# A change to a kernel

A Trainium2 kernel in Tile. Each change is traced through the code before it is run; then its result is given, and at the end why.

## The inputs

From the reference program:

~~~python
D_MODEL = 1024
BATCH = 1
SEQ = 256
DEPTH = 4
HEAD_DIM = 64
N_HEADS = D_MODEL // HEAD_DIM
SWA_KV_HEADS = max(1, N_HEADS // 8)
N_MIXERS = 3
SB_BLOCK = 128
MOBA_BLOCK = 256
MOBA_TOPK = 3
MOBA_QCHUNK = 16
SWA_WINDOW = 128
ROPE_THETA = 10000.0
D_FF = -(-8 * D_MODEL // (3 * 256)) * 256
EPS = 1e-6
kernel_name = "hybrid_sb_moba_swa_adaln_trunk"
_drawn_inputs = setup_inputs
def setup_inputs(seed: int = 0) -> dict:
    key = jax.random.key(seed)
    ks = jax.random.split(key, 20)
    d = D_MODEL
    hd = N_HEADS * HEAD_DIM
    n_sb, n_moba, n_swa = (DEPTH + 2) // 3, (DEPTH + 1) // 3, DEPTH // 3
    def nrm(k, shape, scale):
        return jax.random.normal(k, shape, jnp.float32) * scale
    return {
        "x": nrm(ks[0], (BATCH, SEQ, d), 1.0),
        "c": nrm(ks[1], (BATCH, d), 1.0),
        "ada_w": nrm(ks[2], (DEPTH, d, 6 * d), 0.5 * d ** -0.5),
        "ada_b": nrm(ks[3], (DEPTH, 6 * d), 0.02),
        "norm_gain": 1.0 + nrm(ks[4], (DEPTH, 2, d), 0.02),
        "ffn_w_gate": nrm(ks[5], (DEPTH, d, D_FF), d ** -0.5),
        "ffn_w_up": nrm(ks[6], (DEPTH, d, D_FF), d ** -0.5),
        "ffn_w_down": nrm(ks[7], (DEPTH, D_FF, d), D_FF ** -0.5),
        "sb_w_in": nrm(ks[8], (n_sb, d, 3 * hd), d ** -0.5),
        "sb_w_out": nrm(ks[9], (n_sb, hd, d), hd ** -0.5),
        "moba_w_in": nrm(ks[10], (n_moba, d, 3 * hd), d ** -0.5),
        "moba_qk_gain": 1.0 + nrm(ks[11], (n_moba, 2, HEAD_DIM), 0.02),
        "moba_w_out": nrm(ks[12], (n_moba, hd, d), hd ** -0.5),
        "swa_w_in": nrm(ks[13], (n_swa, d, (N_HEADS + 2 * SWA_KV_HEADS) * HEAD_DIM), d ** -0.5),
        "swa_qk_gain": 1.0 + nrm(ks[14], (n_swa, 2, HEAD_DIM), 0.02),
        "swa_sinks": nrm(ks[15], (n_swa, N_HEADS), 0.5),
        "swa_w_out": nrm(ks[16], (n_swa, hd, d), hd ** -0.5),
    }
def setup_inputs(seed=0):
    import zlib
    import numpy as np
    out = dict(_drawn_inputs(seed))
    spreads = {}
    factors = {'norm_gain': 4.028, 'moba_qk_gain': 8.0, 'swa_qk_gain': 8.0, 'swa_sinks': 200.0}
    for name, (base, spread) in spreads.items():
        noise = np.random.default_rng([zlib.crc32(name.encode()), seed]).standard_normal(out[name].shape)
        drawn = base * np.exp(spread * noise) if base else spread * noise
        out[name] = __import__('jax').numpy.asarray(drawn.astype(out[name].dtype))
    for name, factor in factors.items():
        out[name] = (out[name] * factor).astype(out[name].dtype)
    return out
~~~

## The kernel

This version passes the check below.

~~~python
from contextlib import ExitStack
import numpy as np
import concourse.bass as bass
import concourse.tile as tile
from concourse import mybir
from concourse._compat import with_exitstack
F32 = mybir.dt.float32
F32R = mybir.dt.float32r
BF16 = mybir.dt.bfloat16
AF = mybir.ActivationFunctionType
ALU = mybir.AluOpType
AX = mybir.AxisListType
PSUM = bass.MemoryType.PSUM
P = 128
D = 1024
S = 256
KT = D // P
DEPTH = 4
NH = 16
HD = 64
DFF = 2816
FT = DFF // P
EPS = 1e-6
CH = 2048
NEG = -1.0e30
QK_SCALE = HD ** -0.5
LOG_EXP = "natural_log_exp_and_others"
SILU = "silu_and_others"
MIX = [i % 3 for i in range(DEPTH)]
MOD_ORDER = (
    [(c, k) for k in range(KT) for c in (1, 0)]
    + [(2, k) for k in range(KT)]
    + [(c, k) for k in range(KT) for c in (4, 3)]
    + [(5, k) for k in range(KT)]
)
OUT_HELD = 4
ADA_LAG = 200
W_LAG = 30
MIXER_ADA = {3: 20}
LATE = [3, 1000, 1000, 1000]
FFN_ADA = [20, 20, 14, 0]
SX = S + 2
def n_chunks(kind):
    return {0: 4 + 8 + 4, 1: 4 + 8 + 4, 2: 4 + 1 + 4}[kind] + FT + FT // 2
@with_exitstack
def trunk(ctx: ExitStack, tc, wst, ada, xin, cin, small0, small1, masks, qkg, sinks, ropec, out, depth=DEPTH):
    nc = tc.nc
    sb = lambda name, bufs: ctx.enter_context(tc.tile_pool(name=name, bufs=bufs))
    cpool = sb("const", 1)
    rawp = sb("raw", 5)
    hip = sb("whi", 3)
    lop = sb("wlo", 3)
    xpool = sb("x", 1)
    hpool = sb("h", 1)
    apool = sb("act", 22)
    opool = sb("tmp", 2)
    small = sb("small", 2)
    pp = ctx.enter_context(tc.tile_pool(name="ps", bufs=1, space=PSUM))
    PBUFS = {"pj": 1, "wo": 2, "z": 2, "at": 2, "o": 1}
    def ptile(tag):
        return pp.tile([P, 512], F32, tag=tag, name=f"ps_{tag}", bufs=PBUFS[tag])
    def atile(dt, name):
        return apool.tile([P, 512], dt, tag="act", name=name)
    total_w = sum(n_chunks(MIX[l]) for l in range(depth))
    layer_w = [n_chunks(MIX[l]) for l in range(depth)]
    N_ADA = len(MOD_ORDER) // 2
    events = []
    queue = [("a", l, i) for l in range(depth) for i in range(N_ADA)]
    w = 0
    for l in range(depth):
        n_att = layer_w[l] - FT - FT // 2
        done = 0
        if l == 0:
            for i in range(KT):
                events += [queue.pop(0), ("w", w)]
                w += 1
            done = w
        for slots, last in ((n_att - done, (l, MIXER_ADA.get(l, 20))), (FT + FT // 2, (l + 1, FFN_ADA[l]))):
            n_ada = sum(e[1:] < last for e in queue)
            for i in range(slots):
                events.append(("w", w))
                w += 1
                at = lambda i: min(n_ada, max(i * n_ada // slots, min(4, i))) if slots > FT else n_ada * i * (i + LATE[l]) // (slots * (slots + LATE[l]))
                for _ in range(at(i + 1) - at(i)):
                    events.append(queue.pop(0))
    assert not queue
    w_event = {e[1]: n for n, e in enumerate(events) if e[0] == "w"}
    a_event = {(e[1], e[2]): n for n, e in enumerate(events) if e[0] == "a"}
    raws = {}
    split = {}
    mods = {}
    state = {"dma": 0, "prep": 0, "after": {}}
    cact = cpool.tile([P, D], F32, name="cact")
    def follow(a, b):
        tc.add_manual_dep(
            b.ins, a.ins.name,
            mybir.DependencyInfo(mybir.DependencyClass.NoSync, mybir.DependencyReason.DATA),
            reason="table set order",
        )
    def filler(engine, ins):
        if engine in state["after"]:
            follow(state["after"][engine], ins)
    def issue(n):
        while state["dma"] <= min(n, len(events) - 1):
            e = events[state["dma"]]
            t = rawp.tile([P, CH], F32, tag="raw", name="raw")
            src = wst[e[1]] if e[0] == "w" else ada[e[1] * N_ADA + e[2]]
            nc.sync.dma_start(t, src)
            raws[state["dma"]] = t
            state["dma"] += 1
    def mod_at(l, c, k):
        i = MOD_ORDER.index((c, k))
        if not (l == 0 and i < 2 * KT):
            i = MOD_ORDER.index((c, KT - 1))
        prep(a_event[(l, i // 2)])
        return mod_col(l, c, k)
    def mod_col(l, c, k):
        return mods[l][:, c * KT + k : c * KT + k + 1]
    def ada_chunk(l, i, raw):
        if l not in mods:
            mods[l] = small.tile([P, 48], F32, tag="mod", name="mod")
        m = mods[l]
        for j in range(2):
            c, k = MOD_ORDER[2 * i + j]
            filler("v", nc.vector.scalar_tensor_tensor(
                raw[:, j * D : (j + 1) * D], raw[:, j * D : (j + 1) * D], 1.0, cact,
                ALU.mult, ALU.mult, accum_out=mod_col(l, c, k),
            ))
        cks = [MOD_ORDER[2 * i], MOD_ORDER[2 * i + 1]]
        if l == 0 and i < KT:
            k = cks[0][1]
            both = lambda a: a.rearrange("p (c k) -> p c k", c=2)[:, :, k]
            nc.vector.tensor_add(both(m[:, : 2 * KT]), both(m[:, : 2 * KT]), both(adab_sb[:, : 2 * KT]))
            sc = mod_col(l, 1, k)
            nc.vector.scalar_tensor_tensor(sc, sc, 1.0, gain_sb[:, k : k + 1], ALU.add, ALU.mult)
            todo = []
        elif cks[1][1] == KT - 1:
            todo = [(c, 0, KT) for c in sorted({c for c, _ in cks})]
        else:
            todo = []
        for c, k, n in todo:
            sl = slice(c * KT + k, c * KT + k + n)
            bsl = slice(l * 48 + sl.start, l * 48 + sl.stop)
            nc.vector.tensor_add(m[:, sl], m[:, sl], adab_sb[:, bsl])
            if c in (1, 4):
                g0 = (l * 2 + (c == 4)) * KT + k
                nc.vector.scalar_tensor_tensor(
                    m[:, sl], m[:, sl], 1.0, gain_sb[:, g0 : g0 + n], ALU.add, ALU.mult
                )
    def prep(n):
        n = min(n, len(events) - 1)
        while state["prep"] <= n:
            i = state["prep"]
            issue(i)
            e, raw = events[i], raws.pop(i)
            if e[0] == "a":
                with tc.high_priority(-ADA_LAG):
                    ada_chunk(e[1], e[2], raw)
            else:
                hi = hip.tile([P, CH], F32R, tag="hi", name="hi")
                lo = lop.tile([P, CH], F32R, tag="lo", name="lo")
                with tc.high_priority(-W_LAG):
                    H = CH // 2
                    for j in range(2):
                        cols = slice(j * H, (j + 1) * H)
                        filler("s", nc.scalar.copy(hi[:, cols], raw[:, cols]))
                        filler("v", nc.vector.tensor_sub(lo[:, cols], raw[:, cols], hi[:, cols].bitcast(F32)))
                split[e[1]] = (hi, lo)
            state["prep"] += 1
            issue(i + 4)
    def need(wi, ahead=2):
        prep(w_event[min(wi + ahead, total_w - 1)])
        return split[wi]
    crow = cpool.tile([1, D], F32, name="crow")
    nc.sync.dma_start(crow, cin)
    early = cpool.tile([P, DEPTH * 64], F32, name="early")
    nc.sync.dma_start(early, small0)
    adab_sb = early[:, 0 : DEPTH * 48]
    gain_sb = early[:, DEPTH * 48 :]
    xall = xpool.tile([P, KT * S], F32, name="x")
    for i in range(0, KT * S, 512):
        nc.sync.dma_start(xall[:, i : i + 512], xin[:, i : i + 512])
    xT = [xall[:, k * S : (k + 1) * S] for k in range(KT)]
    issue(3)
    ident = cpool.tile([P, P], F32, name="ident")
    identb = cpool.tile([P, P], BF16, name="identb")
    mask_b = cpool.tile([P, 3 * P], BF16, name="maskb")
    causal_b, window_b, strict_b = mask_b[:, 0:P], mask_b[:, 0 : 2 * P], mask_b[:, 2 * P :]
    sink_sb = cpool.tile([P, NH], F32, name="sinks")
    mean_w = cpool.tile([P, P], F32, name="meanw")
    nc.vector.memset(mean_w, 1.0 / D)
    ones = cpool.tile([1, P], F32, name="ones")
    nc.vector.memset(ones, 1.0)
    eps_t = cpool.tile([P, 1], F32, name="eps")
    nc.vector.memset(eps_t, EPS)
    part = None
    for i in range(0, KT * S, 512):
        sq = opool.tile([P, 512], F32, tag="e", name="sq0", bufs=3)
        state["after"]["s"] = nc.scalar.activation(sq, xall[:, i : i + 512], AF.Square)
        if part is not None:
            state["after"]["v"] = nc.vector.tensor_add(sq, sq, part)
        part = sq
    state["after"]["v"] = nc.vector.tensor_add(part[:, :S], part[:, :S], part[:, S:])
    acc = {"p": ptile("at")}
    nc.tensor.matmul(acc["p"][:, :S], mean_w, part[:, :S], start=True, stop=True)
    tables = {"users": [], "load": None}
    for n in range(2):
        ps = ptile("z")
        cols = slice(n * 512, (n + 1) * 512)
        nc.tensor.matmul(ps, ones, crow[:, cols], start=True, stop=True)
        tables["users"].append(nc.scalar.activation(cact[:, cols], ps, AF.Silu))
    def table_set(name):
        tables["load"] = nc.scalar.preload_act_table_set(name)
        for u in tables["users"]:
            follow(u, tables["load"])
        tables["users"] = []
    def uses_table(ins):
        if tables["load"] is not None:
            follow(tables["load"], ins)
        tables["users"].append(ins)
        return ins
    def sumsq(k, on_pe=False):
        sq = opool.tile([P, S], F32, tag="sq", name="sq", bufs=3)
        if k == KT - 1:
            nc.vector.tensor_mul(sq, xT[k], xT[k])
        else:
            nc.scalar.activation(sq, xT[k], AF.Square)
        if on_pe:
            if k == 0:
                acc["p"] = ptile("at")
            acc["m"] = nc.tensor.matmul(acc["p"][:, :S], mean_w, sq, start=k == 0, stop=k == KT - 1)
            return
        if k == 0:
            acc["t"] = sq
        elif k < KT - 1:
            a = opool.tile([P, S], F32, tag="sqa", name="sqa")
            nc.vector.tensor_add(a, acc["t"], sq)
            acc["t"] = a
        if k == KT - 2:
            acc["p"] = ptile("at")
            nc.tensor.matmul(acc["p"][:, :S], mean_w, acc["t"], start=True, stop=False)
        if k == KT - 1:
            acc["m"] = nc.tensor.matmul(acc["p"][:, :S], mean_w, sq, start=False, stop=True)
    hx = {}
    def scaled(l, sub, k):
        c_scale, c_shift = (1, 0) if sub == 0 else (4, 3)
        a, b = mod_at(l, c_scale, k), mod_at(l, c_shift, k)
        hi = hpool.tile([P, SX], F32R, tag=f"hh{k}", name="hxh")
        lo = hpool.tile([P, SX], F32R, tag=f"hl{k}", name="hxl")
        nc.scalar.activation(hi[:, :S], xT[k], AF.Identity, scale=a)
        nc.vector.scalar_tensor_tensor(lo[:, :S], xT[k], a, hi[:, :S].bitcast(F32), ALU.mult, ALU.subtract)
        b2 = b.to_broadcast([P, 2])
        nc.vector.tensor_copy(hi[:, S:], b2)
        nc.vector.tensor_sub(lo[:, S:], b2, hi[:, S:].bitcast(F32))
        hx[k] = (hi, lo)
    def norm(l, sub, wi=None, tags=None):
        c_scale, c_shift = (1, 0) if sub == 0 else (4, 3)
        rstd = opool.tile([P, S], F32, tag="rstd", name="rstd", bufs=1)
        if sub == 0:
            table_set(LOG_EXP)
        uses_table(nc.scalar.activation(rstd, acc["p"][:, :S], AF.Ln, bias=eps_t))
        uses_table(nc.scalar.activation(rstd, rstd, AF.Exp, scale=-0.5))
        if wi is not None:
            whi, wlo = need(wi)
            banks = [ptile(t) for t in tags]
            for k in range(KT):
                for j in range(2):
                    cols = slice(k * S + j * P, k * S + (j + 1) * P)
                    mm3(banks[j][:, :SX], whi[:, cols], wlo[:, cols], *hx[k], k == 0, k == KT - 1)
        hh, hl = [], []
        for k in range(KT):
            t = opool.tile([P, S], F32, tag="ht", name="ht")
            nc.vector.scalar_tensor_tensor(t, xT[k], mod_at(l, c_scale, k), rstd, ALU.mult, ALU.mult)
            hi = hpool.tile([P, SX], F32R, tag=f"hh{k}", name="hh")[:, :S]
            lo = hpool.tile([P, SX], F32R, tag=f"hl{k}", name="hl")[:, :S]
            if k == 0:
                ins_hi = nc.vector.tensor_scalar_add(hi, t, mod_at(l, c_shift, k))
            else:
                ins_hi = nc.scalar.activation(hi, t, AF.Identity, bias=mod_at(l, c_shift, k))
            ins_lo = nc.vector.scalar_tensor_tensor(
                lo, t, mod_at(l, c_shift, k), hi.bitcast(F32), ALU.add, ALU.subtract
            )
            hh.append(hi)
            hl.append(lo)
            last = {"s": ins_hi, "v": ins_lo}
        if sub == 1:
            tables["users"].append(last["s"])
            table_set(SILU)
        state["after"] = {} if (l, sub) == (0, 0) else last
        if wi is None:
            return hh, hl
        shift = small.tile([P, 2], F32, tag="wsh", name="wsh")
        y = opool.tile([P, 512], F32, tag="e", name="wx", bufs=3)
        for j in range(2):
            nc.vector.tensor_mul(y[:, j * S : (j + 1) * S], banks[j][:, :S], rstd)
            nc.vector.tensor_copy(shift[:, j : j + 1], banks[j][:, S : S + 1])
        return hh, hl, [(y[:, j * S : (j + 1) * S], shift[:, j : j + 1]) for j in range(2)]
    def mm3(ps, whi, wlo, ahi, alo, start, stop):
        first = nc.tensor.matmul(ps, whi, ahi, start=start, stop=False, skip_group_check=True)
        nc.tensor.matmul(ps, whi, alo, start=False, stop=False, skip_group_check=True)
        nc.tensor.matmul(ps, wlo, ahi, start=False, stop=stop, skip_group_check=True)
        return first
    def tt3(ps, hhi, hlo, whi, wlo, start, stop):
        nc.tensor.matmul(ps, hhi, whi, start=start, stop=False, skip_group_check=True)
        nc.tensor.matmul(ps, hhi, wlo, start=False, stop=False, skip_group_check=True)
        nc.tensor.matmul(ps, hlo, whi, start=False, stop=stop, skip_group_check=True)
    def residual(l, c_gate, dt, ps):
        nc.vector.scalar_tensor_tensor(xT[dt], ps, mod_at(l, c_gate, dt), xT[dt], ALU.mult, ALU.add)
        sumsq(dt, c_gate == 2)
        scaled(*((l, 1) if c_gate == 2 else (l + 1, 0)), dt)
    def wide_proj(wbase, hh, hl, tags):
        ps = [[ptile(tags[0]), ptile(tags[1])], [ptile(tags[2]), ptile(tags[3])]]
        for c in range(4):
            whi, wlo = need(wbase + c)
            for kk in range(2):
                k = 2 * c + kk
                for j in range(2):
                    tok = slice(j * P, (j + 1) * P)
                    for n in range(2):
                        cols = slice(kk * D + n * 512, kk * D + (n + 1) * 512)
                        tt3(ps[j][n], hh[k][:, tok], hl[k][:, tok], whi[:, cols], wlo[:, cols], k == 0, k == KT - 1)
        return ps
    def half_proj(wbase, hh, hl, tags):
        ps = [ptile(tags[0]), ptile(tags[1])]
        for j in range(2):
            for c in range(2):
                whi, wlo = need(wbase + c, 2 - c)
                tok = slice(j * P, (j + 1) * P)
                for kk in range(4):
                    k = 4 * c + kk
                    cols = slice(kk * 512, (kk + 1) * 512)
                    tt3(ps[j], hh[k][:, tok], hl[k][:, tok], whi[:, cols], wlo[:, cols], k == 0, k == KT - 1)
        return ps
    def quarter_proj(wi, hh, hl, tags):
        ps = [ptile(tags[0]), ptile(tags[1])]
        whi, wlo = need(wi)
        for j in range(2):
            tok = slice(j * P, (j + 1) * P)
            for k in range(KT):
                cols = slice(k * S, (k + 1) * S)
                tt3(ps[j][:, :S], hh[k][:, tok], hl[k][:, tok], whi[:, cols], wlo[:, cols], k == 0, k == KT - 1)
        return ps
    def evac_v(ps):
        v = [[None, None], [None, None]]
        for j in range(2):
            for n in range(2):
                v[j][n] = atile(F32, "v")
                nc.scalar.copy(v[j][n], ps[j][n])
        return v
    def v_of(v, j, h):
        return v[j][h // 8][:, (h % 8) * HD : (h % 8 + 1) * HD]
    oT = {}
    def apply_v(pair, a_tiles, vf):
        po = ptile("o")
        ats = []
        for hh_ in range(2):
            a = a_tiles[hh_]
            pt = ptile("at")
            for b in range(3):
                blk = slice(b * P, (b + 1) * P)
                nc.tensor.transpose(pt[:, blk], a[:, blk], ident)
            at = opool.tile([P, 384], F32, tag="aT", name="aT", bufs=3)
            nc.scalar.copy(at, pt[:, :384])
            ats.append(at)
        for hh_ in range(2):
            h = 2 * pair + hh_
            rows = slice(hh_ * HD, (hh_ + 1) * HD)
            at = ats[hh_]
            nc.tensor.matmul(po[rows, 0:S], vf(1, h), at[:, P : 3 * P], start=True, stop=False, skip_group_check=True)
            last = nc.tensor.matmul(po[rows, 0:P], vf(0, h), at[:, 0:P], start=False, stop=True, skip_group_check=True)
        if pair % 2 == 0:
            oT["hi", pair // 2] = atile(F32R, "oth")
            oT["lo", pair // 2] = atile(F32R, "otl")
        cols = slice((pair % 2) * S, (pair % 2 + 1) * S)
        hi, lo = oT["hi", pair // 2][:, cols], oT["lo", pair // 2][:, cols]
        nc.scalar.copy(hi, po[:, :S])
        nc.vector.tensor_sub(lo, po[:, :S], hi.bitcast(F32))
        return last
    def o_of(part, k):
        return oT[part, k // 2][:, (k % 2) * S : (k % 2 + 1) * S]
    def out_proj(l, wbase, last_step):
        def part(reg, c, j, ks, first=None):
            whi, wlo = need(wbase + c, 3 - c if c < 2 else 2)
            for k in ks:
                cols = slice(k * S + j * P, k * S + (j + 1) * P)
                ins = mm3(reg, whi[:, cols], wlo[:, cols], o_of("hi", k), o_of("lo", k), k == 0 and first is not False, k == KT - 1)
                if first is not None and first is not False:
                    follow(first, ins)
        banks = [ptile("wo"), ptile("wo")]
        regs = [banks[dt // 2][:, (dt % 2) * S : (dt % 2 + 1) * S] for dt in range(4)]
        for k in range(KT - 1):
            for dt in range(2 if k >= OUT_HELD else 4):
                part(regs[dt], dt // 2, dt % 2, (k,), False if dt % 2 else None)
        last = last_step()
        for k in range(OUT_HELD, KT - 1):
            for dt in (2, 3):
                part(regs[dt], 1, dt % 2, (k,), last)
        for dt in range(4):
            part(regs[dt], dt // 2, dt % 2, (KT - 1,))
        for dt in range(4):
            residual(l, 2, dt, regs[dt])
        for dt, tag in zip(range(4, KT), ("pj", "z", "z", "o")):
            reg = ptile(tag)[:, :S]
            part(reg, dt // 2, dt % 2, range(KT), last)
            residual(l, 2, dt, reg)
    def scores(ps, q, k, rows, mask, diag):
        nc.tensor.matmul(ps[:, 0:S], q[rows, 0:P], k[rows, 0:S], start=True, stop=False, skip_group_check=True)
        nc.tensor.matmul(ps[:, S : S + P], q[rows, P:S], k[rows, P:S], start=False, stop=False, skip_group_check=True)
        nc.tensor.matmul(ps[:, 0 : mask.shape[1]], identb, mask, start=False, stop=True, skip_group_check=True)
        nc.tensor.matmul(ps[:, S : S + P], identb, diag, start=False, stop=True, skip_group_check=True)
    def sb_layer(l, wbase):
        qk = {}
        at = {}
        first = l == 0
        if first:
            hh, hl = norm(l, 0)
            late_constants()
        else:
            hh, hl, wx = norm(l, 0, wbase, ("z", "z"))
        def evac_qk(p, ps):
            t = opool.tile([P, 512], F32, tag="qkT", name="qkT", bufs=4)
            nc.scalar.activation(t[:, 0:S], ps[:, 0:S], AF.Copy, scale=QK_SCALE)
            nc.scalar.copy(t[:, S : 2 * S], ps[:, S : 2 * S])
            qk[p] = t
        def front_0():
            pq = [ptile(t) for t in ("pj", "z", "z", "at")]
            pv = [[ptile("wo"), ptile("wo")], [ptile("o"), ptile("at")]]
            for k in range(KT):
                whi, wlo = need(wbase + k)
                for j in range(2):
                    tok = slice(j * P, (j + 1) * P)
                    for n in range(2):
                        cols = slice(n * 512, (n + 1) * 512)
                        tt3(pv[j][n], hh[k][:, tok], hl[k][:, tok], whi[:, cols], wlo[:, cols], k == 0, k == KT - 1)
                for p in range(4):
                    for j in range(2):
                        cols = slice(D + p * S + j * P, D + p * S + (j + 1) * P)
                        mm3(pq[p][:, j * S : (j + 1) * S], whi[:, cols], wlo[:, cols], hh[k], hl[k], k == 0 and j == 0, k == KT - 1)
            for p in range(4):
                evac_qk(p, pq[p])
            return pv
        def front_n():
            (q, qb), (k, kb) = wx
            nc.vector.tensor_scalar_mul(qb, qb, QK_SCALE)
            qk[0] = opool.tile([P, 512], F32, tag="qkT", name="qkT", bufs=4)
            nc.scalar.activation(qk[0][:, 0:S], q, AF.Identity, scale=QK_SCALE, bias=qb)
            nc.scalar.activation(qk[0][:, S : 2 * S], k, AF.Identity, bias=kb)
            return wide_proj(wbase + 1, hh, hl, ("at", "wo", "wo", "o"))
        v = evac_v(front_0() if first else front_n())
        ahead = 4 if first else 1
        open_proj = {}
        def proj(p, j):
            whi, wlo = need(wbase + 4 + p)
            if j == 0:
                open_proj[p] = ptile("pj")
            ps = open_proj[p]
            for k in range(KT):
                cols = slice(k * S + j * P, k * S + (j + 1) * P)
                mm3(ps[:, j * S : (j + 1) * S], whi[:, cols], wlo[:, cols], hh[k], hl[k], k == 0, k == KT - 1)
            if j == 1:
                evac_qk(p, open_proj.pop(p))
        def weights(p):
            t = qk.pop(p)
            tiles = []
            for hd in range(2):
                z = ptile("z")
                scores(z, t[:, 0:S], t[:, S : 2 * S], slice(hd * HD, (hd + 1) * HD), strict_b, strict_b)
                zz = z[:, 0:384]
                e = opool.tile([P, 512], F32, tag="e", name="e", bufs=3)[:, 0:384]
                nc.scalar.activation(e, zz, AF.Abs)
                nc.scalar.activation(e, e, AF.Exp, scale=-1.0)
                nc.scalar.activation(e, e, AF.Ln, bias=1.0)
                a = opool.tile([P, 384], F32, tag="a", name="a", bufs=4)
                nc.scalar.activation(a, zz, AF.Relu)
                for cols in (slice(0, S), slice(S, S + P)):
                    nc.vector.tensor_tensor_scan(a[:, cols], a[:, cols], e[:, cols], 0.0, ALU.add, ALU.add)
                nc.vector.tensor_sub(a, zz, a)
                nc.scalar.activation(a, a, AF.Exp)
                tiles.append(a)
            at[p] = tiles
        def finish(p):
            return apply_v(p, at.pop(p), lambda j, h: v_of(v, j, h))
        halves = [(p, j) for p in range(ahead, 8) for j in range(2)]
        for p in range(8):
            weights(p)
            for _ in range(2 if p == 0 or not first else 1):
                if halves:
                    proj(*halves.pop(0))
            if p:
                finish(p - 1)
        out_proj(l, wbase + 12, lambda: finish(7))
    def rope_tables(which):
        gt = opool.tile([P, 2, HD], F32, tag="qkg", name="qkg", bufs=1)
        nc.sync.dma_start(gt, qkg[which].unsqueeze(0).to_broadcast([P, 2, HD]))
        rc = atile(F32, "ropec")[:, 0 : 4 * HD].rearrange("p (j c d) -> p j c d", j=2, c=2)
        nc.sync.dma_start(rc, ropec)
        tab = atile(F32, "ropet").rearrange("p (j q c d) -> p j q c d", j=2, q=2, c=2)
        hf = HD // 2
        for qk in range(2):
            g = gt[:, qk, :]
            for j in range(2):
                nc.vector.tensor_mul(tab[:, j, qk, 0, :], rc[:, j, 0, :], g)
                nc.vector.tensor_mul(tab[:, j, qk, 1, 0:hf], rc[:, j, 1, 0:hf], g[:, hf:HD])
                nc.vector.tensor_mul(tab[:, j, qk, 1, hf:HD], rc[:, j, 1, hf:HD], g[:, 0:hf])
        return tab
    def rope(src, n, tab, j, qk, rstd):
        hf = HD // 2
        s3 = src.rearrange("p (h d) -> p h d", d=HD)
        sq = opool.tile([P, 512], F32, tag="e", name="rsq", bufs=3)
        sq3 = sq[:, : n * HD].rearrange("p (h d) -> p h d", d=HD)
        nc.scalar.activation(sq[:, : n * HD], src, AF.Square)
        ss = small.tile([P, 8], F32, tag="ss", name="ss")
        nc.vector.tensor_reduce(ss[:, :n], sq3, AX.X, ALU.add)
        y = atile(F32, "roped")
        y3 = y[:, : n * HD].rearrange("p (h d) -> p h d", d=HD)
        cos = tab[:, j, qk, 0, :].unsqueeze(1).to_broadcast([P, n, HD])
        nc.vector.tensor_mul(y3, s3, cos)
        for f in range(2):
            a, b = slice(f * hf, (f + 1) * hf), slice((1 - f) * hf, (2 - f) * hf)
            sn = tab[:, j, qk, 1, a].unsqueeze(1).to_broadcast([P, n, hf])
            nc.vector.tensor_mul(sq3[:, :, a], s3[:, :, b], sn)
        nc.vector.tensor_add(y3, y3, sq3)
        t = small.tile([P, 8], F32, tag="rst", name="rst")
        nc.vector.tensor_scalar(ss[:, :n], ss[:, :n], 1.0 / HD, EPS, ALU.mult, ALU.add)
        nc.scalar.activation(t[:, :n], ss[:, :n], AF.Ln)
        nc.scalar.activation(t[:, :n], t[:, :n], AF.Exp, scale=-0.5)
        u = small.tile([P, 8], F32, tag="rsu", name="rsu")
        nc.vector.tensor_mul(u[:, :n], ss[:, :n], t[:, :n])
        nc.vector.scalar_tensor_tensor(u[:, :n], u[:, :n], -0.5, t[:, :n], ALU.mult, ALU.mult)
        nc.vector.scalar_tensor_tensor(rstd, u[:, :n], 1.5, t[:, :n], ALU.add, ALU.mult)
        return y
    def softmax(p, q, kk, rows_k, qscale, mask, sink):
        tiles = []
        for hd in range(2):
            h = 2 * p + hd
            rows = slice(hd * HD, (hd + 1) * HD)
            z = ptile("z")
            scores(z, q, kk, rows, mask, causal_b)
            mx = small.tile([P, 2], F32, tag="mx", name="mx")
            nc.vector.tensor_reduce(mx[:, 0:1], z[:, 0:S], AX.X, ALU.max)
            nc.vector.tensor_reduce(mx[:, 1:2], z[:, S : S + P], AX.X, ALU.max)
            sc = qscale[:, :, h]
            nb = small.tile([P, 2], F32, tag="nb", name="nb")
            es = None
            if sink is None:
                nc.vector.scalar_tensor_tensor(nb, mx, -1.0, sc, ALU.mult, ALU.mult)
            else:
                nc.vector.tensor_mul(mx, mx, sc)
                nc.vector.tensor_scalar(nb, mx, sink[:, h : h + 1], -1.0, ALU.max, ALU.mult)
                es = small.tile([P, 2], F32, tag="es", name="es")
                nc.scalar.activation(es, nb, AF.Exp, bias=sink[:, h : h + 1])
            a = opool.tile([P, 384], F32, tag="a", name="a", bufs=4)
            sm = small.tile([P, 2], F32, tag="sm", name="sm")
            nc.scalar.activation(a[:, 0:S], z[:, 0:S], AF.Exp, scale=sc[:, 0:1], bias=nb[:, 0:1], accum_out=sm[:, 0:1])
            nc.scalar.activation(a[:, S : S + P], z[:, S : S + P], AF.Exp, scale=sc[:, 1:2], bias=nb[:, 1:2], accum_out=sm[:, 1:2])
            if es is not None:
                nc.vector.tensor_add(sm, sm, es)
            nc.vector.reciprocal(sm, sm)
            nc.vector.tensor_scalar_mul(a[:, 0:S], a[:, 0:S], sm[:, 0:1])
            nc.scalar.activation(a[:, S : S + P], a[:, S : S + P], AF.Identity, scale=sm[:, 1:2])
            tiles.append(a)
        return tiles
    def transposed(srcs):
        pt = ptile("pj")
        for i, s in enumerate(srcs):
            nc.tensor.transpose(pt[:, i * P : (i + 1) * P], s, ident)
        return pt
    def back(wx):
        for y, b in wx:
            nc.scalar.activation(y, y, AF.Identity, bias=b)
        return transposed([y[:, j * P : (j + 1) * P] for j in range(2) for y, _ in wx])
    def moba_layer(l, wbase):
        hh, hl, wx = norm(l, 0, wbase, ("z", "z"))
        wbase += 1
        tab = rope_tables(0)
        qs = small.tile([P, 2, NH], F32, tag="qscale", name="qscale")
        q, k = {}, {}
        def rope_q(n, j, ps):
            r = small.tile([P, 8], F32, tag="rq", name="rq")
            q[j, n] = rope(ps, 8, tab, j, 0, r)
            nc.vector.tensor_scalar_mul(qs[:, j, 8 * n : 8 * n + 8], r, QK_SCALE)
        def rope_k(n, j, ps):
            r = small.tile([P, 8], F32, tag="rk", name="rk")
            y = rope(ps, 8, tab, j, 1, r)
            y3 = y.rearrange("p (h d) -> p h d", d=HD)
            nc.vector.tensor_mul(y3, y3, r.unsqueeze(2).to_broadcast([P, 8, HD]))
            k[j, n] = y
        at = {}
        qkT = {}
        def turn(p):
            n, cols = p // 4, slice((p % 4) * P, (p % 4 + 1) * P)
            pt = transposed([q[0, n][:, cols], q[1, n][:, cols], k[0, n][:, cols], k[1, n][:, cols]])
            qkT[p] = opool.tile([P, 512], F32, tag="qkT", name="qkT", bufs=4)
            nc.scalar.copy(qkT[p], pt)
        def weights(p):
            qk = qkT.pop(p)
            at[p] = softmax(p, qk[:, 0:S], qk[:, S : 2 * S], None, qs, causal_b, None)
        def finish(p):
            return apply_v(p, at.pop(p), v_head)
        def v_head(j, h):
            t, h = (va, h + 4 * j) if h < 4 else (vb[j], h - 4) if h < 12 else (vc, h - 12 + 4 * j)
            return t[:, h * HD : (h + 1) * HD]
        ps = wide_proj(wbase, hh, hl, ("pj", "wo", "wo", "o"))
        for j in range(2):
            rope_k(0, j, ps[j][1])
            rope_q(0, j, ps[j][0])
        va = atile(F32, "v")
        nc.scalar.copy(va, back(wx))
        ps = wide_proj(wbase + 4, hh, hl, ("z", "at", "z", "at"))
        for j in range(2):
            rope_k(1, j, ps[j][1])
            rope_q(1, j, ps[j][0])
        vb = []
        for ps in half_proj(wbase + 8, hh, hl, ("wo", "o")):
            vb.append(atile(F32, "v"))
            nc.scalar.copy(vb[-1], ps)
        vc = atile(F32, "v")
        for j, ps in enumerate(quarter_proj(wbase + 10, hh, hl, ("wo", "pj"))):
            nc.scalar.copy(vc[:, j * S : (j + 1) * S], ps[:, :S])
        for p in range(3):
            turn(p)
        for p in range(8):
            weights(p)
            if p:
                finish(p - 1)
            if p + 3 < 8:
                turn(p + 3)
        out_proj(l, wbase + 11, lambda: finish(7))
    def swa_layer(l, wbase):
        hh, hl, wx = norm(l, 0, wbase, ("z", "z"))
        tab = rope_tables(1)
        qs = small.tile([P, 2, NH], F32, tag="qscale", name="qscale")
        q = {}
        pb = back(wx)
        pkv = [pb[:, j * S : (j + 1) * S] for j in range(2)]
        vt = atile(F32, "vkv")
        kd = []
        for j in range(2):
            nc.scalar.copy(vt[:, j * P : (j + 1) * P], pkv[j][:, P:S])
            r = small.tile([P, 8], F32, tag="rk", name="rk")
            y = rope(pkv[j][:, 0:P], 2, tab, j, 1, r[:, 0:2])
            y3 = y[:, 0:P].rearrange("p (h d) -> p h d", d=HD)
            d = atile(F32, "kdup")
            d4 = d[:, 0:S].rearrange("p (h c d) -> p h c d", h=2, d=HD)
            for c in range(2):
                nc.vector.tensor_mul(d4[:, :, c, :], y3, r[:, 0:2].unsqueeze(2).to_broadcast([P, 2, HD]))
            kd.append(d)
        pt = transposed([kd[0][:, 0:P], kd[1][:, 0:P], kd[0][:, P:S], kd[1][:, P:S]])
        kT = atile(F32, "kTdup")
        nc.scalar.copy(kT, pt)
        def proj_q(n, tags):
            ps = half_proj(wbase + 1 + 2 * n, hh, hl, tags)
            for j in range(2):
                r = small.tile([P, 8], F32, tag="rq", name="rq")
                q[j, n] = rope(ps[j], 8, tab, j, 0, r)
                nc.vector.tensor_scalar_mul(qs[:, j, 8 * n : 8 * n + 8], r, QK_SCALE)
        at = {}
        qT = {}
        def turn(i):
            n = i // 2
            pt = transposed([q[j, n][:, (2 * (i % 2) + c) * P : (2 * (i % 2) + c + 1) * P] for c in range(2) for j in range(2)])
            t = opool.tile([P, 512], F32, tag="qkT", name="qkT", bufs=4)
            nc.scalar.copy(t, pt)
            qT[2 * i], qT[2 * i + 1] = t[:, 0:S], t[:, S : 2 * S]
        def weights(p):
            kk = kT[:, (p // 4) * S : (p // 4 + 1) * S]
            at[p] = softmax(p, qT.pop(p), kk, None, qs, window_b, sink_sb)
        def finish(p):
            return apply_v(p, at.pop(p), lambda j, h: vt[:, j * P + (h // 8) * HD : j * P + (h // 8 + 1) * HD])
        proj_q(0, ("wo", "wo"))
        turn(0)
        turn(1)
        weights(0)
        proj_q(1, ("at", "o"))
        turn(2)
        turn(3)
        for p in range(1, 8):
            weights(p)
            finish(p - 1)
        out_proj(l, wbase + 5, lambda: finish(7))
    def ffn(l, wbase):
        hh, hl, wx = norm(l, 1, wbase, ("wo", "wo"))
        ahi = [atile(F32R, "ahi") for _ in range(FT // 2)]
        alo = [atile(F32R, "alo") for _ in range(FT // 2)]
        tags = ["pj", "z", "z", "at"]
        def split_a(f, s):
            cols = slice((f % 2) * S, (f % 2 + 1) * S)
            hi, lo = ahi[f // 2][:, cols], alo[f // 2][:, cols]
            nc.scalar.copy(hi, s)
            nc.vector.tensor_sub(lo, s, hi.bitcast(F32))
        def evac(f, ps):
            s = opool.tile([P, S], F32, tag="e", name="silu", bufs=3)
            uses_table(nc.scalar.activation(s, ps[:, 0:S], AF.Silu))
            nc.vector.tensor_mul(s, s, ps[:, S : 2 * S])
            split_a(f, s)
        (g, gb), (u, ub) = wx
        uses_table(nc.scalar.activation(g, g, AF.Silu, bias=gb))
        nc.vector.scalar_tensor_tensor(g, u, ub, g, ALU.add, ALU.mult)
        split_a(0, g)
        banks = [ptile(tags[1]), ptile(tags[2])]
        ws = [need(wbase + 1, 1), need(wbase + 2, 0)]
        for k in range(KT):
            for c in range(2):
                for j in range(2):
                    cols = slice(k * S + j * P, k * S + (j + 1) * P)
                    mm3(banks[c][:, j * S : (j + 1) * S], ws[c][0][:, cols], ws[c][1][:, cols], hh[k], hl[k], k == 0 and j == 0, k == KT - 1)
        for c in range(2):
            evac(c + 1, banks[c])
        for f in range(3, FT):
            whi, wlo = need(wbase + f)
            ps = ptile(tags[f % 4])
            for j in range(2):
                for k in range(KT):
                    cols = slice(k * S + j * P, k * S + (j + 1) * P)
                    mm3(ps[:, j * S : (j + 1) * S], whi[:, cols], wlo[:, cols], hh[k], hl[k], k == 0, k == KT - 1)
            evac(f, ps)
        for dt in range(KT):
            ps = ptile("wo")
            for k in range(FT):
                i = dt * FT + k
                whi, wlo = need(wbase + FT + i // 16)
                cols = slice((i % 16) * P, (i % 16 + 1) * P)
                half = slice((k % 2) * S, (k % 2 + 1) * S)
                mm3(ps[:, :S], whi[:, cols], wlo[:, cols], ahi[k // 2][:, half], alo[k // 2][:, half], k == 0, k == FT - 1)
            if l + 1 < depth:
                residual(l, 5, dt, ps[:, :S])
            else:
                nc.vector.scalar_tensor_tensor(xT[dt], ps[:, :S], mod_at(l, 5, dt), xT[dt], ALU.mult, ALU.add)
                nc.sync.dma_start(out[dt], xT[dt])
    def late_constants():
        nc.sync.dma_start(ident, small1)
        mraw = opool.tile([P, 512], F32, tag="qkT", name="mraw", bufs=4)
        nc.sync.dma_start(mraw[:, : 3 * P], masks)
        nc.vector.tensor_copy(identb, ident)
        nc.vector.tensor_copy(mask_b, mraw[:, : 3 * P])
        nc.sync.dma_start(sink_sb, sinks.to_broadcast([P, NH]))
    prep(3)
    wbase = 0
    for l in range(depth):
        (sb_layer, moba_layer, swa_layer)[MIX[l]](l, wbase)
        wbase += layer_w[l] - FT - FT // 2
        ffn(l, wbase)
        wbase += FT + FT // 2
def _k_major(w, ks):
    n = w.shape[1]
    t = w.reshape(-1, ks, P, n).transpose(0, 2, 1, 3)
    return t.reshape(t.shape[0], P, ks * n)
def _weights(inp, depth=DEPTH):
    out = []
    for l in range(depth):
        kind, j = l % 3, l // 3
        pair = lambda w, p: w[:, np.r_[p * P : (p + 1) * P, D + p * P : D + (p + 1) * P]]
        if kind == 0:
            w = inp["sb_w_in"][j]
            if l == 0:
                out += list(_k_major(np.concatenate([w[:, 2 * D :]] + [pair(w, p) for p in range(4)], 1), 1))
            else:
                out += list(_k_major(pair(w, 0), KT)) + list(_k_major(w[:, 2 * D :], 2))
            for p in range(4 if l == 0 else 1, 8):
                out += list(_k_major(pair(w, p), KT))
            wo = inp["sb_w_out"][j]
        elif kind == 1:
            w = inp["moba_w_in"][j]
            out += list(_k_major(w[:, 2 * D : 2 * D + S], KT))
            for n in range(2):
                out += list(_k_major(w[:, np.r_[n * 512 : n * 512 + 512, D + n * 512 : D + n * 512 + 512]], 2))
            out += list(_k_major(w[:, 2 * D + S : 3 * D - S], 4))
            out += list(_k_major(w[:, 3 * D - S :], KT))
            wo = inp["moba_w_out"][j]
        else:
            w = inp["swa_w_in"][j]
            out += list(_k_major(w[:, D:], KT))
            out += list(_k_major(w[:, :512], 4))
            out += list(_k_major(w[:, 512:D], 4))
            wo = inp["swa_w_out"][j]
        for c in range(4):
            out += list(_k_major(wo[:, c * S : (c + 1) * S], KT))
        for f in range(FT):
            gu = np.concatenate([inp[n][l][:, f * P : (f + 1) * P] for n in ("ffn_w_gate", "ffn_w_up")], 1)
            out += list(_k_major(gu, KT))
        dn = inp["ffn_w_down"][l].reshape(FT, P, KT, P).transpose(2, 0, 1, 3).reshape(FT // 2, 16, P, P)
        out += list(dn.transpose(0, 2, 1, 3).reshape(FT // 2, P, CH))
    return np.ascontiguousarray(np.stack(out))
def _arrays(inp, depth=DEPTH):
    arr = {}
    arr["wst"] = _weights(inp, depth)
    aw = []
    for l in range(depth):
        tiles = inp["ada_w"][l].T.reshape(6, KT, P, D)
        for i in range(0, len(MOD_ORDER), 2):
            aw.append(np.concatenate([tiles[MOD_ORDER[i]], tiles[MOD_ORDER[i + 1]]], 1))
    arr["ada"] = np.ascontiguousarray(np.stack(aw))
    arr["xin"] = np.ascontiguousarray(inp["x"][0, ::-1].T.reshape(KT, P, S).transpose(1, 0, 2).reshape(P, KT * S))
    arr["cin"] = np.ascontiguousarray(inp["c"].reshape(1, D))
    adab = inp["ada_b"].reshape(DEPTH * 48, P).T
    gain = inp["norm_gain"].reshape(DEPTH * 2 * KT, P).T
    arr["small0"] = np.ascontiguousarray(np.concatenate([adab, gain], 1))
    arr["qkg"] = np.ascontiguousarray(np.concatenate([inp["moba_qk_gain"], inp["swa_qk_gain"]], 0))
    arr["sinks"] = np.ascontiguousarray(inp["swa_sinks"].reshape(1, NH))
    f32 = np.float32
    inv = f32(1.0) / (f32(10000.0) ** (np.arange(0, HD, 2, dtype=f32) / f32(HD)))
    ang = (np.arange(S, dtype=f32)[::-1, None] * inv[None, :]).astype(f32)
    cos, sin = np.cos(ang).astype(f32), np.sin(ang).astype(f32)
    tab = np.stack([np.concatenate([cos, cos], 1), np.concatenate([-sin, sin], 1)], 1)
    arr["ropec"] = np.ascontiguousarray(tab.reshape(2, P, 2, HD).transpose(1, 0, 2, 3))
    r, c = np.arange(P)[:, None], np.arange(P)[None, :]
    eye = (r == c).astype(f32)
    causal = np.where(c >= r, 0.0, NEG).astype(f32)
    window = np.where(c < r, 0.0, NEG).astype(f32)
    strict = np.where(c > r, 0.0, NEG).astype(f32)
    arr["small1"] = eye
    arr["masks"] = np.concatenate([causal, window, strict], 1)
    return arr
_NAMES = ["wst", "ada", "xin", "cin", "small0", "small1", "masks", "qkg", "sinks", "ropec"]
def kernel(**inputs):
    import concourse.bacc as bacc
    from concourse.bass_utils import run_bass_kernel_spmd
    arrays = _arrays({k: np.asarray(v) for k, v in inputs.items()})
    nc = bacc.Bacc("TRN2", target_bir_lowering=False, num_devices=1)
    args = [
        nc.dram_tensor(n, arrays[n].shape, mybir.dt.from_np(arrays[n].dtype), kind="ExternalInput").ap() for n in _NAMES
    ]
    args.append(nc.dram_tensor("out", (KT, P, S), F32, kind="ExternalOutput").ap())
    with tile.TileContext(nc) as tc:
        trunk(tc, *args)
    r = run_bass_kernel_spmd(nc, [arrays], core_ids=[0])
    got = r.results[0]["out"]
    return np.ascontiguousarray(got.reshape(D, S).T[::-1])[None]
~~~

## The check

Each version is built for the chip and then run in the instruction-level simulator with its race detector on. The run must end, and the outputs must be finite and agree with the reference within bounds. A version can fail by a data race, a semaphore race, a deadlock, NaN or inf, wrong values, a read of memory that it has not written, or a refusal by the build. The simulator fills memory that was never written with NaN and refuses most reads of bytes that still belong to an earlier tile. Tile gives a tile its slot at its first write; tiles of one tag take their slots in the order in which the code first writes them, while other ready work may be reordered; a deadlock over slots is found when the kernel is built.

## Change 1, to the kernel above

~~~diff
--- before.py
+++ after.py
@@ -80,7 +80,7 @@
             for i in range(slots):
                 events.append(("w", w))
                 w += 1
-                at = lambda i: min(n_ada, max(i * n_ada // slots, min(4, i))) if slots > FT else n_ada * i * (i + LATE[l]) // (slots * (slots + LATE[l]))
+                at = lambda i: n_ada * max(0, i - 5) // (slots - 5) if slots > FT else n_ada * i * (i + LATE[l]) // (slots * (slots + LATE[l]))
                 for _ in range(at(i + 1) - at(i)):
                     events.append(queue.pop(0))
     assert not queue
~~~

### Trace

1. The diff has one hunk, inside the `events` builder. The `slots > FT` branch of the lambda `at` changes from `min(n_ada, max(i * n_ada // slots, min(4, i)))` to `n_ada * max(0, i - 5) // (slots - 5)`. It alters where ada chunks sit among weight chunks in `events`. Indirectly this touches tags `raw` (5 bufs), `hi` and `lo` (3 each), and the `mods` columns. No shapes, banks or operands change.

2. Which phases take the branch? Attention slots are 8 for layer 0 (16 minus `done` = 8), then 16, 9 and 16, all below FT = 22. FFN slots are 22 + 11 = 33. So only the FFN phases change. The divisor is 28, and at(0) = 0 and at(33) = n_ada, so every counted chunk is popped and `assert not queue` holds.

3. Counts per FFN phase:
   - Layer 0, last (1,20): 4 left of layer 0 plus 20 gives 24.
   - Layer 1, last (2,20): 24.
   - Layer 2, last (3,14): 4 + 14 = 18.
   - Layer 3, last (4,0): attention takes chunks 14..19 (`MIXER_ADA` 20), so chunks 20..23 remain, 4.

4. Does a chunk now arrive after its reader in layers 0 to 2? The first reader is `residual(l, 5, 0, ...)`. It needs a(l,23), the 4th chunk, through `mod_at(l,5,0)`, and then a(l+1,7), the 12th, through `scaled(l + 1, 0)`. Before it, the down loop for dt = 0 reaches i = 21, so `need(wbase+FT+1)` with ahead 2 preps up to weight offset 25, with at(25) chunks before it.
   - n_ada = 24: 24*20//28 = 17, at least 12.
   - n_ada = 18: 18*20//28 = 12, exactly the 12th.

   Neither forces extra prep. The attention needs of layer l+1, a(l+1,11) and a(l+1,19), are met by the unchanged totals. Closed.

5. Layer 3, n_ada = 4: at(12) = 1, at(19) = 2, at(25) = 80//28 = 2, at(26) = 3, at(32) = 108//28 = 3, at(33) = 4. The four chunks follow weight offsets 11, 18, 25 and 32. a(3,23) is therefore the very last event, after every weight of the kernel. The old formula gave at(4) = 4, so all four followed offsets 0..3.

6. Who needs a(3,23)? The last layer runs `nc.vector.scalar_tensor_tensor(xT[dt], ps[:, :S], mod_at(l, 5, dt), ...)`. For c = 5, `i = MOD_ORDER.index((c, KT - 1))` = 47, so `prep(a_event[(3, 23)])`. The column for dt = 0 is also written by `nc.vector.tensor_add(m[:, sl], ...)` over all eight columns, run only when `cks[1][1] == KT - 1`, that is in chunk 23. The dt = 0 update therefore truly reads data that depends on chunk 23.

7. At dt = 0 the prep pointer has passed offset 25. The forced prep adds weights 26..32 and then the chunk. Can those tiles obtain slots before the dt = 0 update runs? The last events are w28, w29, w30, w31, w32, a(3,23). With 5 `raw` slots, the raw of a(3,23) takes the slot of w28, which is released only after the `hi` copy and `lo` subtraction of w28.

8. `hi` has 3 slots, so w28 takes the slot of w25. The readers of w25 are matmuls with i // 16 = 3, i = 48..63. Since dt = 2 covers i = 44..65, all of them belong to dt = 2.

9. Could dt = 2 run before the dt = 0 update? `ps = ptile("wo")` has 2 bufs: dt 0 takes one bank, dt 1 the other, dt 2 the first again. That bank is released only after the dt = 0 `scalar_tensor_tensor` has read it. So the loop is: dt 0 update, chunk 23, raw slot of w28, `hi` slot of w25, dt 2 matmuls, `wo` bank of dt 0, dt 0 update.

10. Might reordering break the loop? Every edge is a data dependence or a slot release. Tiles of a tag take slots in code order, so chunk 23's raw cannot overtake w28's. `tc.high_priority` alters priority only. The loop stands on every schedule.

11. Other places: `mods` tag `mod` has 2 bufs; mods[3] reuses mods[1] in FFN 2, after layer 1's last reader. No indices go out of range, since `prep` and `issue` both clamp n to `len(events) - 1`.

12. Layers 0 to 2 hold, layer 2 with no margin. The last FFN places chunk 23 after all weights, yet its first down output needs that chunk while only three weight slots and two `wo` banks exist. The forecast is a cycle over slots, found when the kernel is built, certain and met before any value is computed.

Verdict before the run: it deadlocks (chance of passing: 3 in 100).

### Result

The version deadlocked.

~~~text
DeadlockException: Deadlock detected!
Tile hi_14082 (needed by I-14084, InstTensorCopy from kernel.py::166) is waiting for a slot of tag 'hi' (without tag= or offset=, a tile's tag is its name) of pool 'whi' (bufs=3); all of that tag's slots are held by hi_13988, hi_14044, hi_14074.
Tile ps_wo_14198 (needed by I-14199, InstMatmult from kernel.py::299) is waiting for a slot of tag 'wo' of pool 'ps' (bufs=2); all of that tag's slots are held by ps_wo_13987, ps_wo_14129.
Tile raw_14096 (needed by I-14097, InstDMACopy from kernel.py::108) is waiting for a slot of tag 'raw' (without tag= or offset=, a tile's tag is its name) of pool 'raw' (bufs=5); all of that tag's slots are held by raw_13994, raw_14050, raw_14072, raw_14080, raw_14088.
If the tiles on a line above must be live at the same time, raise bufs= for their tag or give some of them another tag.
  line 824, in kernel: with tile.TileContext(nc) as tc:
~~~

## Trying a fix

Steps 5 to 9 found this cycle. The message shows its three links: `hi_14082` without one of 3 slots, `ps_wo_14198` without one of 2, `raw_14096` without one of 5. The repair must place layer 3's four chunks before its down weights, still starting five slots late.

~~~diff
--- before.py
+++ after.py
@@ -81,5 +81,5 @@
                 events.append(("w", w))
                 w += 1
-                at = lambda i: n_ada * max(0, i - 5) // (slots - 5) if slots > FT else n_ada * i * (i + LATE[l]) // (slots * (slots + LATE[l]))
+                at = lambda i: min(n_ada, max(n_ada * max(0, i - 5) // (slots - 5), min(4, max(0, i - 5)))) if slots > FT else n_ada * i * (i + LATE[l]) // (slots * (slots + LATE[l]))
                 for _ in range(at(i + 1) - at(i)):
                     events.append(queue.pop(0))
~~~

In layer 3 at(6) to at(9) become 1 to 4, so chunk 23 follows weight offset 8 and is prepared before the first down output asks for it. Elsewhere only early counts rise, at most to 4; at(25) stays 17, 17 and 12, and totals stay 24, 24 and 18. The remaining risk is layer 2, whose count of 12 has no margin, and any cycle that the first one hid. Chance of passing: 91 in 100.

The patched version passed the check.

The run confirms that moving layer 3's four chunks to follow offsets 5 to 8 lets every slot be released; it was not run on a chip. The patch cures the fault for the check. It gives up the spread of those chunks over layer 3's FFN weights, where they followed offsets 11, 18, 25 and 32. The try asked for more than the cycle does: by the code, chunk 23 may also follow a down weight such as offset 26, whose `hi` slot is freed by matmuls of dt 0 and dt 1; offset 27 is the first whose `hi` slot waits for dt 2. That placement was not run. Its higher early counts in the other layers were not tested alone. Likely, setting `MIXER_ADA` to 24 for layer 3 would serve too, untested.

## Why change 1 failed

The deciding rule is that tiles of one tag take slots in the order of their first writes and wait while all are held; it comes from the checker's description and the message. That a slot is freed only after its tile's last reader is what the held slots agree with. Before the change, `min(4, i)` protected these lines: layer 3's four chunks followed offsets 0 to 3, ahead of every down weight.

On a chip. The build stops while the instructions are being ordered, so no program exists and nothing reaches a chip.

The trace in hindsight. Steps 5 to 9 decided it, and they hold, except that step 7 leaves out a(3,22): it follows offset 25, so the forced prep takes it too, before offset 26. The cycle is the same with it. Step 9 closes the loop through offset 28 and the slot of offset 25; the message shows the `hi` queue stopping one weight sooner, likely at offset 27 behind offset 24, which is the same cycle. The result agrees with step 10 that reordering does not break it; its remark on `tc.high_priority` rested on no printed line. The no-margin finding of step 4 for layer 2 produced no failure: the patched version still has exactly 12 chunks there and passed.

To carry over. When a change moves work within a shared prefetch order, check for each first reader which earlier entries it forces, and whether those entries' slots are freed only by work that itself waits for that reader.
